# A change to a kernel

A Trainium2 kernel in Tile for eight cores. Each change is traced through the code before it is run; then its result is given, and at the end why.

## The inputs

From the reference program:

~~~python
D_MODEL = 2048
BATCH = 1
SEQ = 256
DEPTH = 2
N_MEM = 256
GRID_W = 64
HEAD_DIM = 128
MIX_WIDTH = D_MODEL
MEM_HEADS = 4
MEM_WIDTH = MEM_HEADS * HEAD_DIM
TOK_WIDTH = MIX_WIDTH - MEM_WIDTH
CHUNK = 128
A_GROUPS = TOK_WIDTH // HEAD_DIM
A_GROUP_DIM = HEAD_DIM
Q_HEADS = TOK_WIDTH // HEAD_DIM
KV_HEADS = 4
Q_PER_KV = Q_HEADS // KV_HEADS
KV_WIDTH = KV_HEADS * HEAD_DIM
Q_BLOCK = 128
ROPE_THETA = 10000.0
ROPE_PAIRS = HEAD_DIM // 4
D_FF = ((8 * D_MODEL // 3 + 255) // 256) * 256
N_MIXERS = 2
N_A = (DEPTH + 1) // 2
N_B = DEPTH // 2
EPS = 1e-6
kernel_name = "hybrid_gmlp_axial_gqa_memory_encoder"
_drawn_inputs = setup_float32
def setup_float32(seed: int = 0) -> dict:
    key = jax.random.key(0)
    ks = jax.random.split(key, 20)
    f32 = jnp.float32
    def nrm(k, shape, fan_in):
        return jax.random.normal(k, shape, f32) * (fan_in ** -0.5)
    def gain(k, shape):
        return 1.0 + 0.02 * jax.random.normal(k, shape, f32)
    return {
        "x": jax.random.normal(ks[0], (BATCH, SEQ, D_MODEL), f32),
        "mem": jax.random.normal(ks[1], (BATCH, N_MEM, D_MODEL), f32),
        "g_mix": gain(ks[2], (DEPTH, D_MODEL)),
        "g_ffn": gain(ks[3], (DEPTH, D_MODEL)),
        "w_in_a": nrm(ks[4], (N_A, D_MODEL, 2 * TOK_WIDTH + MEM_WIDTH), D_MODEL),
        "g_v_a": gain(ks[5], (N_A, TOK_WIDTH)),
        "w_spatial": nrm(ks[6], (N_A, A_GROUPS, CHUNK, CHUNK), CHUNK),
        "b_spatial": 0.02 * jax.random.normal(ks[7], (N_A, A_GROUPS, CHUNK), f32),
        "w_in_b": nrm(ks[8], (N_B, D_MODEL, TOK_WIDTH + 2 * KV_WIDTH + MEM_WIDTH), D_MODEL),
        "g_q_b": gain(ks[9], (N_B, HEAD_DIM)),
        "g_k_b": gain(ks[10], (N_B, HEAD_DIM)),
        "g_mem": gain(ks[11], (DEPTH, D_MODEL)),
        "w_mem_kv": nrm(ks[12], (DEPTH, D_MODEL, 2 * MEM_WIDTH), D_MODEL),
        "g_mq": gain(ks[13], (DEPTH, HEAD_DIM)),
        "g_mk": gain(ks[14], (DEPTH, HEAD_DIM)),
        "w_out": nrm(ks[15], (DEPTH, MIX_WIDTH, D_MODEL), MIX_WIDTH),
        "w_gate_up": nrm(ks[16], (DEPTH, D_MODEL, 2 * D_FF), D_MODEL),
        "w_down": nrm(ks[17], (DEPTH, D_FF, D_MODEL), D_FF),
    }
def setup_float32(seed=0):
    import zlib
    import numpy as np
    out = dict(_drawn_inputs(seed))
    spreads = {}
    factors = {'g_mix': 3.162,
     'g_ffn': 3.025,
     'g_v_a': 4.681,
     'b_spatial': 4.845,
     'g_q_b': 8.0,
     'g_k_b': 8.0,
     'g_mem': 8.0,
     'g_mq': 8.0,
     'g_mk': 8.0}
    for name, (base, spread) in spreads.items():
        noise = np.random.default_rng([zlib.crc32(name.encode()), seed]).standard_normal(out[name].shape)
        drawn = base * np.exp(spread * noise) if base else spread * noise
        out[name] = __import__('jax').numpy.asarray(drawn.astype(out[name].dtype))
    for name, factor in factors.items():
        out[name] = (out[name] * factor).astype(out[name].dtype)
    return out
def setup_inputs():
    return {k: jnp.asarray(v).astype(jnp.bfloat16) for k, v in setup_float32(0).items()}
~~~

## The kernel

This version passes the check below. Parts that the changes do not touch are left out, as marked.

~~~python
import numpy as np
import concourse.bass as bass
from concourse import mybir
from concourse.masks import make_identity
AX = ("core_a", "core_b", "hbm")
GROUPS = [list(range(8))]
BF = mybir.dt.bfloat16
F32 = mybir.dt.float32
H = mybir.dt.float16
AF = mybir.ActivationFunctionType
ALU = mybir.AluOpType
EPS = 1e-6
PACE_US = 2.4
DEP = mybir.DependencyInfo(mybir.DependencyClass.Sync, mybir.DependencyReason.DATA)
D = 2048
# ... lines 16 to 18 left out
FT = ((0, 128), (128, 128), (256, 128), (384, 112), (496, 112), (608, 96))
# ... lines 20 to 38 left out
def kernel(tc, ins, outs):
    nc = tc.nc
    out = outs[0]
    ve, se, te, gp = nc.vector, nc.scalar, nc.tensor, nc.gpsimd
    pid = nc.sync.partition_id()
    j = nc.sync.snap(pid // 2)
    par = nc.sync.snap(pid % 2)
    vpid = nc.vector.partition_id()
    vj = nc.vector.snap(vpid // 2)
    vpar = nc.vector.snap(vpid % 2)
    vp64 = nc.vector.snap(vpar * 64)
    vp128 = nc.vector.snap(vpar * 128)
    vp256 = nc.vector.snap(vpar * 256)
    vq256 = nc.vector.snap(256 - vp256)
# ... lines 53 to 59 left out
    ):
        def mm(name="mm"):
            return mmp.tile([128, 512], F32, name=name, tag="mm")
        def tr(cols=512, dt=H):
            return trp.tile([128, cols], dt, name="tr", tag="tr")
# ... lines 65 to 68 left out
        def wload(out, in_, us=None):
            d = nc.sync.dma_start(out=out, in_=in_)
            if us is None:
                us = 2.0 / 333e3
                for v in out.shape:
                    us *= v
                if 2 * out.shape[-1] < 512:
                    us *= 2
            start = paced[-1][1] if paced else 0.0
            for (_, e, prev) in reversed(paced):
                if e <= start - PACE_US:
                    tc.add_manual_dep(d.ins, prev.ins.name, DEP, reason="pace")
                    break
            while held:
                tc.add_manual_dep(d.ins, held.pop().ins.name, DEP, reason="hold")
            paced.append((start, start + us, d))
            return d
# ... lines 86 to 105 left out
        wa = kview(ins["w_in_a"][0])
        w_in_a = wp.tile([128, 16, 640], BF, name="w_in_a", tag="w_in", bufs=1)
        def load_in_a(k0, k1):
            for (o, n, off) in ((0, 256, pid * 192), (256, 256, pid * 192 + 1536), (512, 128, j * 128 + 3072)):
                d = wload(w_in_a[:, k0:k1, o:o + n], wa[:, k0:k1, bass.ds(off, n)])
# ... lines 111 to 118 stand in the diff
        def load_kv(l):
            t = wp.tile([128, 2, 1024], BF, name=f"w_kv{l}", tag="w_kv", bufs=1)
            for i in range(2):
                wload(t[:, i, :], ins["w_mem_kv"][l][128 * i:128 * i + 128, :])
            return t
        w_kv = [load_kv(0), None]
        def load_wout(l):
            t = wp.tile([128, 16, 256], BF, name=f"w_out{l}", tag="w_out", bufs=1)
            v = t[:].rearrange("p (r s) c -> p r s c", s=2)
            w = ins["w_out"][l]
            if l == 0:
                tok = w[0:1536, :].rearrange("(r s) c -> s r c", s=192)
                for r in (0, 4):
# ... lines 132 to 144 stand in the diff
            o, n = CH[ci]
            t = gu[l].get((ci, kh, gi)) or wp.tile([128, 8, 384], BF, name=f"gu{l}_{ci}{gi}{kh}", tag="gu", bufs=7)
            for k in ks:
                wload(t[:, k:k + 4, 0:n], src[:, 8 * kh + k:8 * kh + k + 4, bass.ds(pid * FL + (gi * FF + o), n)])
            gu[l][ci, kh, gi] = t
        GU = [(ci, gi, kh) for ci in range(2) for gi in range(2) for kh in range(2)]
# ... lines 151 to 161 left out
        ident_h = cp.tile([128, 128], H, name="ident_h")
        ve.tensor_copy(out=ident_h[:], in_=ident[:])
        ident_f = cp.tile([128, 128], F32, name="ident_f")
        ve.tensor_copy(out=ident_f[:], in_=ident[:])
# ... lines 166 to 171 left out
        eps_t = cp.tile([128, 1], F32, name="eps_t")
# ... lines 173 to 175 left out
        def keep(n):
            p = mm()
            for _ in range(n):
                te.matmul(p[:], lhsT=ident[:], rhs=wk[:], start=True, stop=True)
        def power(o, s, w):
            gp.tensor_tensor(out=o, in0=s, in1=neghalf[:, 0:w], op=ALU.pow)
        def sum8(o, in_, n):
# ... lines 183 to 198 stand in the diff
                sem = cc.sems[nsem[0]]
                nsem[0] += 1
                pat = "R p f -> S p R f" if kind == "repeat" else "R p S f -> S p R f"
                inc = cc.remote_dma_broadcast_einops(dst[:], src[:], remote_sem=sem, **{kind: pat})
                cc.wait_inc(sem, inc, acquire=[dst[:]])
            def stats(ev, name, col=128):
                r = ap.tile([128, 1], F32, name=name, bufs=2)
                sum8(r[:], ev[:, :, col], D)
                power(r[:], r[:], 1)
                r2 = ap.tile([128, 1], F32, name=name + "s", bufs=2)
                ve.tensor_scalar(out=r2[:], in0=r[:], scalar1=128.0 ** -0.5, scalar2=None, op0=ALU.mult)
                return r, r2
            def xtile(ev, kt):
                R, i = divmod(kt, 2)
                return ev[:, R, 64 * i:64 * i + 64].bitcast(H)
# ... lines 214 to 216 left out
            def own_stats(own, h, pay_t):
                junk = ap.tile([128, 256], BF, name="junk", bufs=2)
# ... lines 219 to 233 left out
            for h in range(2):
                for jt in range(2):
                    last = ve.tensor_scalar(out=pays[h][1][:, 128 * jt:128 * jt + 128], in0=xp[h][:, 128 * jt:128 * jt + 128],
# ... lines 237 to 240 left out
            gate = load_in_a(4, 8)
# ... lines 242 to 250 left out
            for i in range(2):
                ve.tensor_scalar(out=mgT[:, 0, i, :], in0=mT[:, 256 * i:256 * i + 256], scalar1=gM[:, i:i + 1],
                                 scalar2=None, op0=ALU.mult)
            mss = ap.tile([128, 2], F32, name="mss")
            for h in range(2):
                junk = ap.tile([128, 256], BF, name="junk", bufs=2)
                se.activation(out=junk[:], in_=m_own[:, h, :], func=AF.Square, accum_out=mss[:, h:h + 1])
# ... lines 258 to 264 stand in the diff
                    for i in range(2):
                        te.matmul(ps[n][:], lhsT=mgT[:, l, i, 128 * h:128 * h + 128], rhs=w_kv[l][:, i, 512 * n:512 * n + 512],
# ... lines 267 to 288 stand in the diff
            gcomb = cp.tile([128, 2], F32, name="gcomb")
            p = tr(512, BF)
            te.transpose(p[:, 0:4], rows_q[:], ident[0:4, 0:4])
            te.transpose(p[:, 4:8], rows_f[:], ident[0:4, 0:4])
            gqk_m = cp.tile([128, 4], F32, name="gqk_m")
# ... lines 294 to 308 left out
            rows_v = cp.tile([1, 192], BF, name="rows_v")
            nc.sync.dma_start(out=rows_v[:], in_=ins["g_v_a"][0][bass.ds(pid * 192, 192)].rearrange("(o f) -> o f", o=1))
            ind_d = nc.inline_tensor(np.repeat(np.eye(2, dtype=np.float32), 128, axis=1), name="ind2")
            ind_f = cp.tile([2, 192], F32, name="ind_f")
            nc.sync.dma_start(out=ind_f[:], in_=ind_d[:, bass.ds(par * 64, 192)])
# ... lines 314 to 329 stand in the diff
                if jt == 0:
                    state["pay"] = payload()
                    state["sq"] = ap.tile([128, 2, 128], BF, name="sq", bufs=2)
                pay_t, pay = state["pay"]
                xs = xT[:, jt, 128 * h:128 * h + 128]
                ve.tensor_tensor(out=xs, in0=xs, in1=src, op=ALU.add)
                se.activation(out=state["sq"][:, jt, :], in_=xs, func=AF.Square)
                last = ve.tensor_scalar(out=pay[:, 128 * jt:128 * jt + 128], in0=xs,
                                        scalar1=gT[:, gcol + jt:gcol + jt + 1], scalar2=None, op0=ALU.mult)
                def fin():
                    p = tr(2, F32)
                    for i in range(2):
                        te.matmul(p[:, 0:1], lhsT=state["sq"][:, i, :], rhs=ones[:], start=(i == 0), stop=(i == 1))
                    c = se.activation(out=pay_t[:, 128:129], in_=p[:, 0:1], func=AF.Copy)
                    bcast(ev, pay_t)
                    return c
                return last, fin
            rmem = []
            def mem_take(l):
# ... lines 349 to 360 stand in the diff
                                  accum_out=ss[:, h:h + 1])
# ... lines 362 to 368 stand in the diff
                for h in range(2):
                    ve.tensor_scalar(out=kh[:, h, :], in0=p[:, 256 * h:256 * h + 128], scalar1=rmem[h][0][:],
                                     scalar2=ss[:, h:h + 1], op0=ALU.mult, op1=ALU.mult)
                return kh
            def mem_keys_t(l, kh):
                kmT = ap.tile([128, 2, 128], H, name="kmT", bufs=2)
# ... lines 375 to 380 left out
            def probs(parts, scs, n):
                sm = ap.tile([128, n], F32, name=f"sm{n}", bufs=2)
                nb = ap.tile([128, n], F32, name=f"nb{n}", bufs=2)
                prs = []
                i = 0
                for s, k in parts:
                    ve.tensor_reduce(out=nb[:, i:i + k], in_=s.rearrange("p (a b) -> p a b", a=k),
                                     axis=mybir.AxisListType.X, op=ALU.max)
# ... lines 389 to 395 stand in the diff
                        i += 1
                return prs, sm
            def norm_diag(sm, i):
                dg = ap.tile([128, 128], H, name="dg", bufs=4)
                ve.tensor_scalar(out=dg[:], in0=ident_h[:], scalar1=sm[:, i:i + 1], scalar2=None, op0=ALU.mult)
                return dg
            def out_proj(l, h, gcol, other=None, oat=12):
                state = {}
                for jt in range(2):
                    p = mm()
                    for kt in range(16):
                        R, i = divmod(kt, 2)
                        if other and (jt, kt) == (0, oat):
                            other()
                        te.matmul(p[:, 0:128], lhsT=w_out[l][:, kt, 128 * jt:128 * jt + 128],
                                  rhs=evmix[h][:, R, 128 * i:128 * i + 128], start=(kt == 0), stop=(kt == 15))
                    last = send_x(h, jt, state, gcol, evx[1][h], p[:, 0:128])
                return last
            def gate_up(l, ci, h, ev, r, between=None):
                n = CH[ci][1]
                ps = [mm(), mm()]
                for gi in range(2):
                    if gi and between:
                        between()
# ... lines 420 to 426 stand in the diff
                def send():
                    p = tr()
                    for i in range(3):
                        o, w = FT[3 * ci + i]
                        te.transpose(p[0:w, 128 * i:128 * i + 128], a[:, o - CH[ci][0]:o - CH[ci][0] + w], ident_h[:])
                    if ci == 0:
                        ve.tensor_copy(out=aT[h][0][:], in_=p[:, 0:384])
# ... lines 434 to 440 stand in the diff
                    for R in range(8):
                        yield i, R, FT[3 * ci + i][1]
            def down_x(l, h, jt, ci, p, other=None):
                for n, (i, R, kk) in enumerate(ftiles(ci)):
# ... lines 445 to 494 left out
                junk = ap.tile([128, 256], BF, name="junk", bufs=2)
# ... lines 496 to 510 left out
            junk = ap.tile([128, 128], BF, name="junkv", bufs=1)
# ... lines 512 to 520 left out
            for h in range(2):
                t = tr()
                te.transpose(t[:, 0:128], ub[h][:, 0:128], ident_h[:])
                te.transpose(t[0:64, 128:256], ub[h][:, 128:192], ident_h[:])
                tus.append(t)
            pv = mm()
            te.matmul(pv[:, 0:192], lhsT=row1[:], rhs=rows_v[:], start=True, stop=True)
            keep(6)
# ... lines 529 to 535 stand in the diff
            for h in range(2):
                t = tus[h]
                u = ap.tile([128, 256], H, name="uT", bufs=2)
# ... lines 539 to 541 left out
            mp = [ap.tile([128, 256], H, name="mp", bufs=2) for h in range(2)]
# ... lines 543 to 551 left out
            for h in range(2):
                dg = norm_diag(sm, h)
# ... lines 554 to 563 left out
            for h in range(2):
# ... lines 565 to 575 left out
                last = se.activation(out=mp[h][64:128, 128:256], in_=pm[64:128, 0:128], func=AF.Copy)
# ... lines 577 to 582 left out
            pk1 = [mem_kv(1, 0)]
            last, fin = out_proj(0, 0, 4)
            hold(last)
            load_gu(0, *GU[3], ks=(4,))
            last, fin = out_proj(0, 1, 4, fin)
            hold(last)
# ... lines 589 to 614 stand in the diff
            send()
            warm(AF.Exp)
            st = {}
            down_x(0, 0, 1, 0, pa[1])
            down_x(0, 0, 0, 1, pa[0])
            send_x(0, 0, st, 2, evx[0][0], pa[0][:, 0:128])
            down_x(0, 0, 1, 1, pa[1])
            _, fin = send_x(0, 1, st, 2, evx[0][0], pa[1][:, 0:128])
            st = {}
            for jt in range(2):
                p = mm()
                down_x(0, 1, jt, 0, p, fin if jt == 0 else None)
                down_x(0, 1, jt, 1, p)
# ... lines 628 to 634 stand in the diff
                p = mm()
# ... lines 636 to 829 stand in the diff
            wd[1] = load_wd(1)
            keep(2)
            fin()
            r3 = [stats(evx[1][h], f"rx{h}") for h in range(2)]
            xtok = ap.tile([128, 2, 256], F32, name="xtok", tag="yt")
            def mid1():
                for h in range(2):
                    p = tr(256, F32)
                    for jt in range(2):
                        te.transpose(p[:, 128 * jt:128 * jt + 128], xT[:, jt, 128 * h:128 * h + 128], ident_f[:])
# ... lines 840 to 846 stand in the diff
                evf = evx[0][h][:, :, 0:128].bitcast(BF)
                nc.sync.dma_start(out=out[0, 128 * h:128 * h + 128, :].rearrange("p (r f) -> p r f", r=8), in_=evf)
            send = ffn_up(1, evx[1], r3, mid1)
            p = mm()
# ... lines 851 to 854 left out
            ps = [mm(), mm()]
# ... lines 856 to 861 left out
~~~

## The check

Each version is built for the chip and then run in the instruction-level simulator with its race detector on. The run must end, and the outputs must be finite and agree with the reference within bounds. A version can fail by a data race, a semaphore race, a deadlock, NaN or inf, wrong values, a read of memory that it has not written, or a refusal by the build. The simulator fills memory that was never written with NaN and refuses most reads of bytes that still belong to an earlier tile. Tile gives a tile its slot at its first write; tiles of one tag take their slots in the order in which the code first writes them, while other ready work may be reordered; a deadlock over slots is found when the kernel is built.

## Change 1, to the kernel above

~~~diff
--- before.py
+++ after.py
@@ -111,8 +111,8 @@
             return d
         def load_in_b(t, n0, n1):
             wb = kview(ins["w_in_b"][0])
-            kv = ((384, 128, j * 128 + 1536), (512, 128, j * 128 + 2048))
-            qs = ((0, 256, j * 384 + par * 128), (256, 128, j * 128 + 2560))
+            kv = ((512, 128, j * 128 + 1536), (640, 128, j * 128 + 2048))
+            qs = ((0, 384, j * 384), (384, 128, j * 128 + 2560))
             pieces = [(p, k0) for part in (kv, qs) for k0 in range(0, 16, 4) for p in part]
             for (o, n, off), k0 in pieces[n0:n1]:
                 wload(t[:, k0:k0 + 4, o:o + n], wb[:, k0:k0 + 4, bass.ds(off, n)])
@@ -132,13 +132,12 @@
                     wload(v[:, r:r + 4, 0, :], tok[0:128, r:r + 4])
                 wload(v[0:64, :, 1, :], tok[128:192])
             else:
-                tok = w[0:1536, :].rearrange("(m s) c -> s m c", s=384)
-                vm = t[:].rearrange("p (m e s) c -> p m e s c", e=2, s=2)
-                for e in range(2):
-                    wload(vm[:, :, e, 0, :], tok[256 * e:256 * e + 128])
-                for e in range(2):
-                    wload(vm[0:64, :, e, 1, :], tok[128 + 64 * e:192 + 64 * e])
-            wload(v[64:128, :, 1, :], w[1536:2048, :].rearrange("(r p) c -> p r c", p=64))
+                v4 = t[:].rearrange("p (j g) c -> p j g c", g=4)
+                tok = w[0:1536, :].rearrange("(j g p) c -> p j g c", g=3, p=128)
+                for i in range(4):
+                    wload(v4[:, i, 0:3, :], tok[:, i])
+                wload(v4[:, :, 3, :], w[1536:2048, :].rearrange("(j p) c -> p j c", p=128))
+                return t
             return t
         def load_gu(l, ci, gi, kh, ks=(0, 4)):
             src = kview(ins["w_gate_up"][l])
@@ -183,16 +182,18 @@
             jk = ap.tile([128, 8], F32, name="jk8", bufs=2)
             ve.tensor_tensor_reduce(out=jk[:], in0=in_, in1=ones8[:], scale=1.0 / n, scalar=EPS, op0=ALU.mult, op1=ALU.add,
                                     accum_out=o)
-        evx = [[ap.tile([128, 8, 129], F32, name=f"evx{b}{h}") for h in range(2)] for b in range(2)]
-        evm = [ap.tile([128, 8, 97], F32, name=f"evm{h}") for h in range(2)]
-        eva = [[ap.tile([FT[3 * ci][1], 8, 384], H, name=f"eva{h}{ci}") for ci in range(2)] for h in range(2)]
+        evx0 = ap.tile([128, 2, 8, 129], F32, name="evx0")
+        evx = [[evx0[:, h] for h in range(2)], [ap.tile([128, 8, 129], F32, name=f"evx1{h}") for h in range(2)]]
+        evm = [ap.tile([128, 8, 128], F32, name=f"evm{h}") for h in range(2)]
+        eva = [[ap.tile([128, 8, 384], H, name=f"eva{h}{ci}") for ci in range(2)] for h in range(2)]
         evmix = [e[0][:].rearrange("p r f -> p (r f)")[:, 0:2048].rearrange("p (r f) -> p r f", r=8) for e in eva]
+        xsel = eva[0][1][:].rearrange("p r f -> p (r f)")[:, 0:2048]
         aT = [[ap.tile([FT[3 * ci][1], 384], H, name=f"aT{h}{ci}") for ci in range(2)] for h in range(2)]
         for h in range(2):
             gp.memset(aT[h][1][96:112, 256:384], 0.0)
         evrv = [ap.tile([128, 8, 1], F32, name=f"evrv{h}") for h in range(2)]
         xT = ap.tile([128, 2, 256], F32, name="xT")
-        shared = [t[:] for t in (*evx[0], *evx[1], *evm, *evrv, *eva[0], *eva[1])]
+        shared = [t[:] for t in (evx0, *evx[1], *evm, *evrv, *eva[0], *eva[1])]
         with tc.collective(replica_groups=GROUPS, shared_outs=shared, sems=29) as cc:
             nsem = [0]
             def bcast(dst, src, kind="repeat"):
@@ -258,7 +259,7 @@
             for i in range(2):
                 se.activation(out=mgT[:, 1, i, :], in_=mT[:, 256 * i:256 * i + 256], func=AF.Copy, scale=gM[:, 2 + i:3 + i])
             def mem_kv(l, h, between=None):
-                pk = ap.tile([128, 8, 97], F32, name="pk", tag="pd", bufs=2)
+                pk = ap.tile([128, 8, 128], F32, name="pk", tag="pd", bufs=2)
                 pq = pk[:].bitcast(H).rearrange("p (j q) c -> p j q c", q=2)
                 ps = [mm(), mm()]
                 for n in range(2):
@@ -267,22 +268,29 @@
                                   start=(i == 0), stop=(i == 1))
                 if between:
                     between()
-                c = gp.tensor_copy(out=pk[:, :, 96], in_=mss[:, h:h + 1].to_broadcast([128, 8]))
-                if l == 0 and h == 0:
-                    tc.add_manual_dep(c.ins, gate.ins.name, DEP, reason="the weights first")
+                if l == 0:
+                    c = gp.tensor_copy(out=pk[:, :, 96], in_=mss[:, h:h + 1].to_broadcast([128, 8]))
+                    if h == 0:
+                        tc.add_manual_dep(c.ins, gate.ins.name, DEP, reason="the weights first")
                 k4 = ps[0][:].rearrange("p (j c) -> p j c", j=4)
                 ve.tensor_copy(out=pq[:, :, 0, 0:128], in_=k4)
                 se.activation(out=pq[:, :, 1, 0:128], in_=k4, func=AF.Copy)
+                if l == 1:
+                    v4 = ps[1][:].rearrange("p (j c) -> p j c", j=4)
+                    ve.tensor_copy(out=pq[:, :, 0, 128:256], in_=v4)
+                    se.activation(out=pq[:, :, 1, 128:256], in_=v4, func=AF.Copy)
+                    return pk
                 v4 = ps[1][:].rearrange("p (j q c) -> p j q c", j=4, q=2)
                 if h == 0:
                     ve.tensor_copy(out=pq[:, :, :, 128:192], in_=v4)
                 else:
                     se.activation(out=pq[:, :, :, 128:192], in_=v4, func=AF.Copy)
                 return pk
-            def mem_send(h, pk):
-                bcast(evm[h], pk, "rearrange")
-            for h in range(2):
-                mem_send(h, mem_kv(0, h))
+            def mem_send(l, h, pk):
+                n = 128 if l else 97
+                bcast(evm[h][:, :, 0:n], pk[:, :, 0:n], "rearrange")
+            for h in range(2):
+                mem_send(0, h, mem_kv(0, h))
             for h in range(2):
                 se.activation(out=xT[:, :, 128 * h:128 * h + 128], in_=xp[h][:, 0:256].rearrange("p (a b) -> p a b", a=2),
                               func=AF.Copy)
@@ -314,16 +322,18 @@
             w_out = [load_wout(0), None]
             w_kv[1] = load_kv(1)
             rope_d = nc.inline_tensor(rope_tables(), name="rope_tab")
-            rt = ap.tile([128, 2, 2, 2, 32], F32, name="rt")
+            rt = ap.tile([128, 3, 2, 2, 32], F32, name="rt", tag="yt")
             rows_b = cp.tile([1, 2, 128], BF, name="rows_b")
             nc.sync.dma_start(out=rows_b[:, 0, :], in_=ins["g_q_b"][:, :])
             nc.sync.dma_start(out=rows_b[:, 1, :], in_=ins["g_k_b"][:, :])
             gqk = cp.tile([128, 2, 128], BF, name="gqk")
-            rtab = cp.tile([128, 2, 2, 3, 128], H, name="rtab")
+            rtab = cp.tile([128, 3, 2, 2, 128], H, name="rtab")
             gu = [{}, {}]
             for g in GU[:2]:
                 load_gu(0, *g)
-            wload(rt[:].rearrange("p h a b f -> p h a (b f)"), rope_d[:, :, :].rearrange("(h p) a d -> p h a d", p=128), 0.4)
+            rv_ = rt[:].rearrange("p h a b f -> p h a (b f)")
+            wload(rv_[:, 0:2], rope_d[:, :, :].rearrange("(h p) a d -> p h a d", p=128), 0.4)
+            wload(rv_[:, 2], rope_d[bass.ds(par * 128, 128), :, :], 0.2)
             row1 = cp.tile([1, 128], BF, name="row1")
             ve.memset(row1[:], 1.0)
             def send_x(h, jt, state, gcol, ev, src):
@@ -349,12 +359,13 @@
                 if not rmem:
                     rmem.extend(stats(evm[h], f"rmem{h}", 96) for h in range(2))
                 p = mm()
+                nc_ = 128 if l else 96
                 for h in range(2):
                     for R in range(8):
-                        te.matmul(p[:, 256 * h:256 * h + 192], lhsT=ident_h[:], rhs=evm[h][:, R, 0:96].bitcast(H),
+                        te.matmul(p[:, 256 * h:256 * h + 2 * nc_], lhsT=ident_h[:], rhs=evm[h][:, R, 0:nc_].bitcast(H),
                                   start=(R == 0), stop=(R == 7))
                 ss = ap.tile([128, 2], F32, name="kms", bufs=1)
-                vm = ap.tile([128, 2, 64], H, name="vm", bufs=2)
+                vm = ap.tile([128, 2, 2 * nc_ - 128], H, name=f"vm{l}")
                 junk = ap.tile([128, 256], BF, name="junk", bufs=2)
                 for h in range(2):
                     se.activation(out=junk[:, 0:128], in_=p[:, 256 * h:256 * h + 128], func=AF.Square, scale=rmem[h][1][:],
@@ -362,7 +373,7 @@
                 se.activation(out=ss[:], in_=ss[:], func=AF.Identity, bias=eps_t[:])
                 power(ss[:], ss[:], 2)
                 for h in range(2):
-                    se.activation(out=vm[:, h, :], in_=p[:, 256 * h + 128:256 * h + 192], func=AF.Copy, scale=rmem[h][0][:])
+                    se.activation(out=vm[:, h, :], in_=p[:, 256 * h + 128:256 * h + 2 * nc_], func=AF.Copy, scale=rmem[h][0][:])
                 return p, ss, vm
             def mem_keys(l, p, ss):
                 kh = ap.tile([128, 2, 128], H, name="kmh", bufs=1)
@@ -389,7 +400,7 @@
                     ve.scalar_tensor_tensor(out=nb[:, i:i + k], in0=nb[:, i:i + k], scalar=-1.0, in1=scs[:, i:i + k],
                                             op0=ALU.mult, op1=ALU.mult)
                     for q in range(k):
-                        pr = ap.tile([128, 256], H, name="pr", bufs=6)
+                        pr = ap.tile([128, 256], H, name="pr", bufs=4)
                         se.activation(out=pr[:], in_=s[:, 256 * q:256 * q + 256], func=AF.Exp, scale=scs[:, i:i + 1],
                                       bias=nb[:, i:i + 1], accum_out=sm[:, i:i + 1])
                         prs.append(pr)
@@ -420,7 +431,7 @@
                     for kt in range(16):
                         te.matmul(ps[gi][:, 0:n], lhsT=xtile(ev, kt), rhs=gu[l][ci, kt // 8, gi][:, kt % 8, 0:n],
                                   start=(kt == 0), stop=(kt == 15))
-                s = ap.tile([128, 384], H, name="s", bufs=2)
+                s = ap.tile([128, 384], H, name="s", tag="pd", bufs=2)
                 a = ap.tile([128, 384], H, name="a", bufs=2)
                 se.activation(out=s[:, 0:n], in_=ps[0][:, 0:n], func=AF.Silu, scale=r[0][:])
                 ve.scalar_tensor_tensor(out=a[:, 0:n], in0=ps[1][:, 0:n], scalar=r[0][:], in1=s[:, 0:n], op0=ALU.mult, op1=ALU.mult)
@@ -434,7 +445,7 @@
                     else:
                         ve.tensor_copy(out=aT[h][1][0:112, 0:256], in_=p[0:112, 0:256])
                         se.activation(out=aT[h][1][0:96, 256:384], in_=p[0:96, 256:384], func=AF.Copy)
-                    bcast(eva[h][ci], aT[h][ci])
+                    bcast(eva[h][ci][0:FT[3 * ci][1]], aT[h][ci])
                 return send
             def ftiles(ci):
                 for i in range(3):
@@ -529,7 +540,7 @@
             scq = ssq
             prs, sm = probs([(s[:], 2)], scq, 2)
             for h in range(2):
-                t = ap.tile([128, 192], F32, name="vg", bufs=2)
+                t = ap.tile([128, 192], F32, name="vg", tag="red", bufs=2)
                 ve.tensor_tensor(out=t[:], in0=vg[h][:], in1=pv[:, 0:192], op=ALU.mult)
                 vg[h] = t
             uT = []
@@ -589,26 +600,25 @@
             for g in GU[4:]:
                 load_gu(0, *g)
             wd = [load_wd(0), None]
-            w_in_b = wp.tile([128, 16, 640], BF, name="w_in_b", tag="w_in", bufs=1)
+            w_in_b = wp.tile([128, 16, 768], BF, name="w_in_b", tag="w_in", bufs=1)
             load_in_b(w_in_b, 0, 10)
             pk1.append(mem_kv(1, 1, fin))
             r1 = [stats(evx[1][h], f"rx{h}") for h in range(2)]
             for h in range(2):
-                mem_send(h, pk1[h])
+                mem_send(1, h, pk1[h])
             def mid0():
                 p = mm()
                 te.matmul(p[:, 0:256], lhsT=row1[:], rhs=rows_b[:].rearrange("o a d -> o (a d)"), start=True, stop=True)
                 ve.tensor_copy(out=gqk[:].rearrange("p a d -> p (a d)"), in_=p[:, 0:256])
-                for i in range(3):
-                    g4 = gqk[:, i // 2, :].rearrange("p (b s f) -> p b s f", b=2, s=2)
-                    for h in range(2):
-                        c4 = rtab[:, h, 0, i, :].rearrange("p (b s f) -> p b s f", b=2, s=2)
-                        s4 = rtab[:, h, 1, i, :].rearrange("p (b s f) -> p b s f", b=2, s=2)
-                        for s_ in range(2):
-                            ve.tensor_tensor(out=c4[:, :, s_, :], in0=rt[:, h, 0], in1=g4[:, :, s_, :], op=ALU.mult)
-                        ve.scalar_tensor_tensor(out=s4[:, :, 0, :], in0=rt[:, h, 1], scalar=-1.0, in1=g4[:, :, 1, :],
-                                                op0=ALU.mult, op1=ALU.mult)
-                        ve.tensor_tensor(out=s4[:, :, 1, :], in0=rt[:, h, 1], in1=g4[:, :, 0, :], op=ALU.mult)
+                for h, i in ((0, 0), (1, 0), (2, 0), (2, 1)):
+                    g4 = gqk[:, 0 if h == 2 else 1, :].rearrange("p (b s f) -> p b s f", b=2, s=2)
+                    c4 = rtab[:, h, 0, i, :].rearrange("p (b s f) -> p b s f", b=2, s=2)
+                    s4 = rtab[:, h, 1, i, :].rearrange("p (b s f) -> p b s f", b=2, s=2)
+                    for s_ in range(2):
+                        ve.tensor_tensor(out=c4[:, :, s_, :], in0=rt[:, h, 0], in1=g4[:, :, s_, :], op=ALU.mult)
+                    ve.scalar_tensor_tensor(out=s4[:, :, 0, :], in0=rt[:, h, 1], scalar=-1.0, in1=g4[:, :, 1, :],
+                                            op0=ALU.mult, op1=ALU.mult)
+                    ve.tensor_tensor(out=s4[:, :, 1, :], in0=rt[:, h, 1], in1=g4[:, :, 0, :], op=ALU.mult)
             send = ffn_up(0, evx[1], r1, mid0)
             pa = [mm(), mm()]
             down_x(0, 0, 0, 0, pa[0])
@@ -628,7 +638,6 @@
                 last, finB = send_x(1, jt, st, 2, evx[0][1], p[:, 0:128])
             hold(last)
             load_in_b(w_in_b, 10, 16)
-            rx2 = [stats(evx[0][0], "rx0")]
             kT = ap.tile([128, 2, 128], H, name="kT")
             vt = ap.tile([128, 2, 128], H, name="vt")
             def z_kv(h, others={}):
@@ -636,194 +645,190 @@
                 for kt in range(16):
                     if kt in others:
                         others[kt]()
-                    te.matmul(p[:, 0:256], lhsT=xtile(evx[0][h], kt), rhs=w_in_b[:, kt, 384:640], start=(kt == 0), stop=(kt == 15))
+                    te.matmul(p[:, 0:256], lhsT=xtile(evx[0][h], kt), rhs=w_in_b[:, kt, 512:768], start=(kt == 0), stop=(kt == 15))
                 return p
-            def z_q(h, others={}):
+            def z_q(q, others={}):
                 p = mm()
                 for kt in range(16):
                     if kt in others:
                         others[kt]()
-                    te.matmul(p[:, 0:384], lhsT=xtile(evx[0][h], kt), rhs=w_in_b[:, kt, 0:384], start=(kt == 0), stop=(kt == 15))
+                    te.matmul(p[:, 0:256], lhsT=xsel[:, 128 * kt:128 * kt + 128], rhs=w_in_b[:, kt, 256 * q:256 * q + 256],
+                              start=(kt == 0), stop=(kt == 15))
                 return p
-            def rope(h, y, i0, i1, yt):
+            rx2 = ap.tile([128, 2, 2], F32, name="rx2")
+            def stats1(h):
+                sum8(rx2[:, h, 0:1], evx0[:, h, :, 128], D)
+                power(rx2[:, h, 0:1], rx2[:, h, 0:1], 1)
+                ve.tensor_scalar(out=rx2[:, h, 1:2], in0=rx2[:, h, 0:1], scalar1=128.0 ** -0.5, scalar2=None, op0=ALU.mult)
+            def rope(h, y, n, out):
+                yt = ap.tile([128, 2, 128 * n], H, name=f"yt{n}", bufs=3 - n)
                 yr, t2 = yt[:, 0], yt[:, 1]
-                ve.tensor_tensor(out=yr.rearrange("p a b -> p (a b)"), in0=y,
-                                 in1=rtab[:, h, 0, i0:i1, :].rearrange("p a b -> p (a b)"), op=ALU.mult)
+                ve.tensor_tensor(out=yr, in0=y, in1=rtab[:, h, 0, 0:n, :].rearrange("p a b -> p (a b)"), op=ALU.mult)
                 y4 = y.rearrange("p (b s f) -> p b s f", s=2, f=32)
-                t4 = t2.rearrange("p i (b s f) -> p (i b) s f", s=2, f=32)
-                s4 = rtab[:, h, 1, i0:i1, :].rearrange("p i (b s f) -> p (i b) s f", s=2, f=32)
+                t4 = t2.rearrange("p (b s f) -> p b s f", s=2, f=32)
+                s4 = rtab[:, h, 1, 0:n, :].rearrange("p i (b s f) -> p (i b) s f", s=2, f=32)
                 for s_ in range(2):
                     ve.tensor_tensor(out=t4[:, :, s_, :], in0=y4[:, :, 1 - s_, :], in1=s4[:, :, s_, :], op=ALU.mult)
+                ve.tensor_tensor(out=out, in0=yr, in1=t2, op=ALU.add)
             def elem_k(h, p):
-                r, r2 = rx2[h]
+                r, r2 = rx2[:, h, 0:1], rx2[:, h, 1:2]
                 sk = ap.tile([128, 1], F32, name="ssk", bufs=2)
                 junk = ap.tile([128, 256], BF, name="junk", bufs=2)
-                se.activation(out=junk[:, 0:128], in_=p[:, 0:128], func=AF.Square, scale=r2[:], accum_out=sk[:])
+                se.activation(out=junk[:, 0:128], in_=p[:, 0:128], func=AF.Square, scale=r2, accum_out=sk[:])
                 se.activation(out=sk[:], in_=sk[:], func=AF.Identity, bias=eps_t[:])
                 power(sk[:], sk[:], 1)
-                yt = ap.tile([128, 2, 1, 128], H, name="yk")
-                rope(h, p[:, 0:128], 2, 3, yt)
-                se.activation(out=vt[:, h, :], in_=p[:, 128:256], func=AF.Copy, scale=r[:])
-                qk = ap.tile([128, 3, 128], H, name="qk", bufs=2)
-                ve.tensor_tensor(out=yt[:, 0, 0, :], in0=yt[:, 0, 0, :], in1=yt[:, 1, 0, :], op=ALU.add)
-                ve.tensor_scalar(out=qk[:, 2, :], in0=yt[:, 0, 0, :], scalar1=r[:], scalar2=sk[:], op0=ALU.mult, op1=ALU.mult)
-                return qk
-            def rope_q(h, qr, qk):
-                yt = ap.tile([128, 2, 2, 128], H, name="yt", tag="yq", bufs=2)
-                rope(h, qr[:, 0:256], 0, 2, yt)
-                ve.tensor_tensor(out=qk[:, 0:2, :], in0=yt[:, 0], in1=yt[:, 1], op=ALU.add)
+                kk = ap.tile([128, 128], H, name="kk", bufs=2)
+                rope(h, p[:, 0:128], 1, kk[:])
+                se.activation(out=vt[:, h, :], in_=p[:, 128:256], func=AF.Copy, scale=r)
+                ve.tensor_scalar(out=kk[:], in0=kk[:], scalar1=r, scalar2=sk[:], op0=ALU.mult, op1=ALU.mult)
+                return kk
+            def trans_k(h, kk):
+                t = tr()
+                te.transpose(t[:, 0:128], kk[:], ident_h[:])
+                ve.tensor_copy(out=kT[:, h, :], in_=t[:, 0:128])
             def raw_q(p):
-                qr = ap.tile([128, 384], H, name="qr", bufs=2)
-                se.activation(out=qr[:], in_=p[:, 0:384], func=AF.Copy)
+                qr = ap.tile([128, 256], H, name="qr", bufs=2)
+                se.activation(out=qr[:], in_=p[:, 0:256], func=AF.Copy)
                 return qr
-            def squares(h, qr, cs, ss=None):
-                ss = ss or ap.tile([128, 3], F32, name="ssq3", bufs=2)
+            def rope_q(q, qr):
+                qk = ap.tile([128, 256], H, name="qk", bufs=2)
+                n = 2 - q
+                rope(2, qr[:, 0:128 * n], n, qk[:, 0:128 * n])
+                return [qk[:, 0:128], (qk, qr)[q][:, 128:256]]
+            def squares(qr):
+                ss = ap.tile([128, 2], F32, name="ssq2", bufs=2)
                 junk = ap.tile([128, 256], BF, name="junk", bufs=2)
-                for c in cs:
-                    se.activation(out=junk[:, 0:128], in_=qr[:, 128 * c:128 * c + 128], func=AF.Square, scale=rx2[h][1][:],
-                                  accum_out=ss[:, c:c + 1])
-                if cs[-1] == 2:
-                    se.activation(out=ss[:], in_=ss[:], func=AF.Identity, bias=eps_t[:])
-                    power(ss[:], ss[:], 3)
+                for c in range(2):
+                    sl = qr[:, 128 * c:128 * c + 128]
+                    ve.tensor_tensor_reduce(out=junk[:, 0:128], in0=sl, in1=sl, scale=rr[:], scalar=EPS, op0=ALU.mult,
+                                            op1=ALU.add, accum_out=ss[:, c:c + 1])
+                power(ss[:], ss[:], 2)
                 return ss
-            def q_scale(h, ss):
-                sc = ap.tile([128, 3], F32, name="sc3", bufs=2)
-                ve.tensor_scalar(out=sc[:], in0=ss[:], scalar1=rx2[h][1][:], scalar2=None, op0=ALU.mult)
-                return sc
-            def trans_k(h, qk):
+            def trans_q(qk):
                 t = tr()
-                te.transpose(t[:, 0:128], qk[:, 2, :], ident_h[:])
-                ve.tensor_copy(out=kT[:, h, :], in_=t[:, 0:128])
-            def trans_q(h, qk, qm):
-                t = tr()
-                te.transpose(t[:, 0:128], qk[:, 0, :], ident_h[:])
-                te.transpose(t[:, 128:256], qk[:, 1, :], ident_h[:])
-                te.transpose(t[:, 256:384], qm[:], ident_h[:])
-                qT = ap.tile([128, 3, 128], H, name="qT", bufs=2)
-                se.activation(out=qT[:].rearrange("p a b -> p (a b)"), in_=t[:, 0:384], func=AF.Copy)
+                for i in range(2):
+                    te.transpose(t[:, 128 * i:128 * i + 128], qk[i], ident_h[:])
+                qT = ap.tile([128, 2, 128], H, name="qT", bufs=2)
+                se.activation(out=qT[:].rearrange("p a b -> p (a b)"), in_=t[:, 0:256], func=AF.Copy)
                 return qT
-            def scores(qT):
-                s, s2 = mm(), mm()
+            def scores(q, qT):
+                s = mm()
                 for i in range(2):
-                    te.matmul(s[:, 256 * i:256 * i + 256], lhsT=qT[:, i, :], rhs=kT[:].rearrange("p a b -> p (a b)"),
+                    keys = kmT1 if (q, i) == (1, 1) else kT
+                    te.matmul(s[:, 256 * i:256 * i + 256], lhsT=qT[:, i, :], rhs=keys[:].rearrange("p a b -> p (a b)"),
                               start=True, stop=True)
-                te.matmul(s2[:, 0:256], lhsT=qT[:, 2, :], rhs=kmT1[:].rearrange("p a b -> p (a b)"), start=True, stop=True)
-                return s, s2
-            def maxes(parts, scf):
-                nb = ap.tile([128, 3], F32, name="nb3", bufs=2)
-                i = 0
-                for s, k in parts:
-                    ve.tensor_reduce(out=nb[:, i:i + k], in_=s.rearrange("p (a b) -> p a b", a=k),
-                                     axis=mybir.AxisListType.X, op=ALU.max)
-                    if i == 0:
-                        sc = scf()
-                    ve.scalar_tensor_tensor(out=nb[:, i:i + k], in0=nb[:, i:i + k], scalar=-1.0, in1=sc[:, i:i + k],
-                                            op0=ALU.mult, op1=ALU.mult)
-                    i += k
-                return nb, sc
-            def exps(parts, sc, nb):
-                sm = ap.tile([128, 3], F32, name="sm3", bufs=2)
+                return s
+            def maxes(s, ss):
+                nb = ap.tile([128, 2], F32, name="nb2b", bufs=2)
+                ve.tensor_reduce(out=nb[:], in_=s[:].rearrange("p (a b) -> p a b", a=2), axis=mybir.AxisListType.X, op=ALU.max)
+                sc = ap.tile([128, 2], F32, name="sc2", bufs=2)
+                ve.tensor_scalar(out=sc[:], in0=ss[:], scalar1=rsel[:, 0, 1:2], scalar2=None, op0=ALU.mult)
+                ve.scalar_tensor_tensor(out=nb[:], in0=nb[:], scalar=-1.0, in1=sc[:], op0=ALU.mult, op1=ALU.mult)
+                return sc, nb
+            def exps(s, sc, nb):
+                sm = ap.tile([128, 2], F32, name="sm2b", bufs=2)
                 prs = []
-                for s, k in parts:
-                    for q in range(k):
-                        i = len(prs)
-                        pr = ap.tile([128, 256], H, name="pr", bufs=6)
-                        se.activation(out=pr[:], in_=s[:, 256 * q:256 * q + 256], func=AF.Exp, scale=sc[:, i:i + 1],
-                                      bias=nb[:, i:i + 1], accum_out=sm[:, i:i + 1])
-                        prs.append(pr)
+                for i in range(2):
+                    pr = ap.tile([128, 256], H, name="pr", bufs=4)
+                    se.activation(out=pr[:], in_=s[:, 256 * i:256 * i + 256], func=AF.Exp, scale=sc[:, i:i + 1],
+                                  bias=nb[:, i:i + 1], accum_out=sm[:, i:i + 1])
+                    prs.append(pr)
                 return prs, sm
             def norm_t(prs, sm):
                 ve.reciprocal(out=sm[:], in_=sm[:])
-                pa, pb = tr(512, F32), tr(512, F32)
-                for i in range(3):
+                pa = tr(512, F32)
+                for i in range(2):
                     dg = norm_diag(sm, i)
                     for kc in range(2):
-                        o = (pa, pb)[i // 2][:, 256 * (i % 2) + 128 * kc:256 * (i % 2) + 128 * kc + 128]
-                        te.matmul(o, lhsT=prs[i][:, 128 * kc:128 * kc + 128], rhs=dg[:], start=True, stop=True)
-                pT = ap.tile([128, 3, 2, 128], H, name="pT3", bufs=2)
-                se.activation(out=pT[:, 2].rearrange("p a b -> p (a b)"), in_=pb[:, 0:256], func=AF.Copy)
-                return pT, pa
-            def norm_copy(pT, pa):
-                ve.tensor_copy(out=pT[:, 0].rearrange("p a b -> p (a b)"), in_=pa[:, bass.ds(vp256, 256)])
-                ve.tensor_copy(out=pT[:, 1].rearrange("p a b -> p (a b)"), in_=pa[:, bass.ds(vq256, 256)])
-                return pT
-            def values(pT):
+                        o = 256 * kc + 128 * i
+                        te.matmul(pa[:, o:o + 128], lhsT=prs[i][:, 128 * kc:128 * kc + 128], rhs=dg[:], start=True, stop=True)
+                return pa
+            def values(q, pT):
                 p = mm()
-                for kc in range(2):
-                    te.matmul(p[:, 0:128], lhsT=vt[:, kc, :], rhs=pT[:, 0, kc, :], start=(kc == 0), stop=(kc == 1))
-                for kc in range(2):
-                    te.matmul(p[64:128, 128:256], lhsT=vm1[:, kc, :], rhs=pT[:, 2, kc, :], start=(kc == 0), stop=(kc == 1))
-                for kc in range(2):
-                    te.matmul(p[0:64, 128:256], lhsT=vh[:, kc, :], rhs=pT[:, 1, kc, :], start=(kc == 0), stop=(kc == 1))
+                for a, b, v in ((0, 256, vt),) if q == 0 else ((0, 128, vt), (128, 256, vm1)):
+                    for kc in range(2):
+                        te.matmul(p[:, a:b], lhsT=v[:, kc, :], rhs=pT[:, 256 * kc + a:256 * kc + b], start=(kc == 0), stop=(kc == 1))
                 return p
-            def send_mix(h, p):
-                mp = ap.tile([128, 256], H, name="mp", bufs=2)
-                if h == 0:
-                    last = ve.tensor_copy(out=mp[:], in_=p[:, 0:256])
-                else:
-                    last = se.activation(out=mp[:], in_=p[:, 0:256], func=AF.Copy)
-                bcast(evmix[h], mp)
-                return last
+            stats1(0)
             pk0 = z_kv(0, {4: finB})
             w_out[1] = load_wout(1)
             for g in GU[:4]:
                 load_gu(1, *g)
             k0 = elem_k(0, pk0)
             kp1, ks1, vm1 = mem_take(1)
-            rx2.append(stats(evx[0][1], "rx1"))
+            stats1(1)
+            rsel = ap.tile([128, 1, 2], F32, name="rsel")
+            half = bass.ds(vpar, 1)
+            ve.tensor_copy(out=xsel.bitcast(F32).rearrange("p (o r f) -> p o r f", o=1, r=8), in_=evx0[:, half, :, 0:128])
             trans_k(0, k0)
             kh1 = mem_keys(1, kp1, ks1)
+            ve.tensor_copy(out=rsel[:], in_=rx2[:, half, :])
+            rr = ap.tile([128, 1], F32, name="rr")
+            ve.tensor_tensor(out=rr[:], in0=rsel[:, 0, 1:2], in1=rsel[:, 0, 1:2], op=ALU.mult)
             pk1 = z_kv(1)
             k1 = elem_k(1, pk1)
             late = {}
             def mid_k():
                 late["kmT"] = mem_keys_t(1, kh1)
-                late["vh"] = ap.tile([128, 2, 64], H, name="vh")
-                ve.tensor_copy(out=late["vh"][:], in_=vt[:, :, bass.ds(vp64, 64)])
-            pq0 = z_q(0, {10: mid_k})
-            kmT1, vh = late["kmT"], late["vh"]
+                trans_k(1, k1)
+            pq0 = z_q(0, {14: mid_k})
+            kmT1 = late["kmT"]
             qr0 = raw_q(pq0)
-            rope_q(0, qr0, k0)
-            ss0 = squares(0, qr0, (0, 1, 2))
-            def mid_t():
-                trans_k(1, k1)
+            qk0 = rope_q(0, qr0)
+            ss0 = squares(qr0)
             def mid_q():
-                late["qT"] = trans_q(0, k0, qr0[:, 256:384])
+                late["qT"] = trans_q(qk0)
             def mid_s():
-                late["s"] = scores(late["qT"])
-            pq1 = z_q(1, {2: mid_t, 8: mid_q, 12: mid_s})
+                late["s"] = scores(0, late["qT"])
+            pq1 = z_q(1, {8: mid_q, 14: mid_s})
             s0 = late["s"]
-            parts0 = [(s0[0][:], 2), (s0[1][:, 0:256], 1)]
-            nb0, sc0 = maxes(parts0, lambda: q_scale(0, ss0))
+            sc0, nb0 = maxes(s0, ss0)
             qr1 = raw_q(pq1)
-            rope_q(1, qr1, k1)
-            prs0 = exps(parts0, sc0, nb0)
-            r2 = rx2[1][1]
-            rr = ap.tile([128, 1], F32, name="rr")
-            ve.tensor_tensor(out=rr[:], in0=r2[:], in1=r2[:], op=ALU.mult)
-            ss1 = ap.tile([128, 3], F32, name="ssq3", bufs=2)
-            junk = ap.tile([128, 256], BF, name="junk", bufs=2)
-            for c in range(3):
-                sl = qr1[:, 128 * c:128 * c + 128]
-                ve.tensor_tensor_reduce(out=junk[:, 0:128], in0=sl, in1=sl, scale=rr[:], scalar=EPS, op0=ALU.mult,
-                                        op1=ALU.add, accum_out=ss1[:, c:c + 1])
-            power(ss1[:], ss1[:], 3)
-            qT1 = trans_q(1, k1, qr1[:, 256:384])
-            s1 = scores(qT1)
-            nt0 = norm_t(*prs0)
-            parts1 = [(s1[0][:], 2), (s1[1][:, 0:256], 1)]
-            nb1, sc1 = maxes(parts1, lambda: q_scale(1, ss1))
-            keep(4)
-            p0 = values(norm_copy(*nt0))
-            prs1 = exps(parts1, sc1, nb1)
-            send_mix(0, p0)
+            prs0 = exps(s0, sc0, nb0)
+            qk1 = rope_q(1, qr1)
+            ss1 = squares(qr1)
+            qT1 = trans_q(qk1)
+            pa0 = norm_t(*prs0)
+            s1 = scores(1, qT1)
+            pT0 = ap.tile([128, 512], H, name="pT3", bufs=2)
+            se.activation(out=pT0[:], in_=pa0[:], func=AF.Copy)
+            sc1, nb1 = maxes(s1, ss1)
+            keep(2)
+            p0 = values(0, pT0)
+            prs1 = exps(s1, sc1, nb1)
+            mp0 = ap.tile([128, 256], H, name="mp", bufs=2)
+            ve.tensor_copy(out=mp0[:], in_=p0[:, 0:256])
+            bcast(evmix[0], mp0)
             warm(AF.Silu)
             keep(2)
-            pT1 = norm_copy(*norm_t(*prs1))
-            p1 = values(pT1)
-            send_mix(1, p1)
-            last, fin = out_proj(1, 0, 6)
-            last, fin = out_proj(1, 1, 6, fin, 0)
+            pa1 = norm_t(*prs1)
+            pT1 = ap.tile([128, 512], H, name="pT3", bufs=2)
+            ve.tensor_copy(out=pT1[:, 0:256], in_=pa1[:, 0:256])
+            se.activation(out=pT1[:, 256:512], in_=pa1[:, 256:512], func=AF.Copy)
+            p1 = values(1, pT1)
+            mp1 = ap.tile([128, 256], H, name="mp", bufs=2)
+            se.activation(out=mp1[:], in_=p1[:, 0:256], func=AF.Copy)
+            bcast(evmix[1], mp1)
+            wo = w_out[1][:].rearrange("p (j g) c -> p j g c", g=4)
+            po = [mm(), mm()]
+            for jt in range(2):
+                for n in range(8):
+                    j4, e = divmod(n, 2)
+                    te.matmul(po[jt][:, 0:256].rearrange("p (h t) -> p h t", h=2), lhsT=wo[:, j4, e, 128 * jt:128 * jt + 128],
+                              rhs=evmix[0][:, 2 * j4:2 * j4 + 2, 128 * e:128 * e + 128], start=(n == 0), stop=False)
+            fin = None
+            for h in range(2):
+                st = {}
+                for jt in range(2):
+                    if h and jt:
+                        fin()
+                    for n in range(8):
+                        j4, e = divmod(n, 2)
+                        te.matmul(po[jt][:, 128 * h:128 * h + 128], lhsT=wo[:, j4, 2 + e, 128 * jt:128 * jt + 128],
+                                  rhs=evmix[1][:, 2 * j4 + h, 128 * e:128 * e + 128], start=False, stop=(n == 7))
+                    last, fin_ = send_x(h, jt, st, 6, evx[1][h], po[jt][:, 128 * h:128 * h + 128])
+                    if jt:
+                        fin = fin_
             hold(last)
             for g in GU[4:]:
                 load_gu(1, *g)
@@ -840,7 +845,7 @@
                     ve.tensor_copy(out=xtok[:, h, :], in_=p[:])
             def finish(h, p, c0, c1):
                 n = (c1 - c0) // 2
-                fo = ap.tile([128, n], F32, name=f"fo{n}", bufs=2)
+                fo = ap.tile([128, n], F32, name=f"fo{n}", tag="mp", bufs=2)
                 ve.tensor_tensor(out=fo[:].bitcast(BF), in0=p[:, 0:c1 - c0], in1=xtok[:, h, c0:c1], op=ALU.add)
                 bcast(evx[0][h][:, :, c0 // 2:c1 // 2], fo)
             def store(h):
~~~

### Trace

1. The diff, hunk by hunk.
 - `load_in_b`: column offsets 512/640 for K and V, 0:384 and 384:512 for Q; tile `w_in_b`.
 - `load_wout`: the `else` branch is rewritten and ends in its own `return t`; the line `wload(v[64:128, :, 1, :], w[1536:2048, :]...)` that followed both branches is deleted.
 - Shared tiles: `evx0` joins two tiles, `evm` grows to 128 columns, `eva` to 128 partitions, `xsel` aliases `eva[0][1]`.
 - `mem_kv`/`mem_send`/`mem_take`: layer 1 carries all 128 V columns and no statistic.
 - `rt` gets a third table and tag `yt`; `rtab` is reshaped.
 - `pr` bufs 6 to 4; `s` to tag `pd`; `vg` to tag `red`; `fo` to tag `mp`.
 - `eva` broadcast is sliced to `FT[3*ci][1]` partitions.
 - Layer 1 attention and its output projection are rewritten per query half.

2. `load_in_b`. `pieces` holds kv 4 x 2 = 8 and qs 4 x 2 = 8, 16 in all; the calls take 0:10 and 10:16. Columns: 0:384 Q, 384:512 memory Q, 512:640 K, 640:768 V, which is all of the 768 columns. `z_kv` reads 512:768, and `z_q(q)` reads 256q:256q+256, so q=0 takes heads 0 and 1, q=1 takes head 2 and the memory query. Every byte read is loaded.

3. `load_wout(1)`. `v4` is (j g) with g=4. `wload(v4[:, i, 0:3, :], tok[:, i])` for i=0..3 fills g 0..2, and `v4[:, :, 3, :]` takes rows 1536:2048. All 16 column tiles on 128 partitions are written, and `wo[:, j4, e]` and `wo[:, j4, 2 + e]` read them as head pairs and memory. That branch closes.

4. `load_wout(0)`. After the change the `l == 0` branch consists of `wload(v[:, r:r + 4, 0, :], tok[0:128, r:r + 4])` for r=0 and r=4, then `wload(v[0:64, :, 1, :], tok[128:192])`, then `return t`. With `v = t[:].rearrange("p (r s) c -> p r s c", s=2)`, the even kt (0, 2, ..., 14) are written on all 128 partitions, while the odd kt (1, 3, ..., 15) are written on partitions 0:64 only. Does anything still write partitions 64:128 of odd kt? The former writer was the deleted line with `w[1536:2048, :]`, which stood at the outer indentation and served both branches. The printed context of the hunk shows no replacement in the first branch; the new memory load sits inside `else`.

5. Who reads those bytes? `out_proj(0, 0, 4)` runs kt 0..15 with `lhsT=w_out[l][:, kt, 128 * jt:128 * jt + 128]`. First trip kt=0: fully loaded. Second trip kt=1: partitions 64:128 of the stationary operand are unwritten. Middle kt=7 and last kt=15: the same. The slice covers all 128 partitions, so nothing skips the missing half. `w_out` is created as `w_out = [load_wout(0), None]`, the layer-0 tile of the printed code with tag `w_out`, bufs=1, and layer 1's tile comes much later, so no earlier `w_out` tile can have filled the slot. The moving operand does hold memory-head data in those rows: `mp[h][64:128, 128:256]` is written and broadcast to `evmix`. The product therefore consumes unwritten weights on every core, on every schedule. Finding: a read of never written SBUF, which the simulator holds as NaN.

6. Shared tiles. `bcast(eva[h][ci][0:FT[3 * ci][1]], aT[h][ci])` matches the 112 partitions of `aT[h][1]` and the 128 of `aT[h][0]`. `evx[0][h] = evx0[:, h]` is a slice that later code indexes the same way. Could a peer's layer-1 `eva[0][1]` write land while `xsel` is still read? That send needs all cores' `evx[1]`, each needing all `evmix[1]`, including this core's `mp1`, which follows `z_q(1)`, the last reader of `xsel`. The chain orders it.

7. `xsel` copy. `xsel.bitcast(F32)` is 1024 words, viewed as 1 x 8 x 128, equal to `evx0[:, half, :, 0:128]`. The source spans both halves dynamically, and both were received before. Finite fp16 pairs cannot form an fp32 NaN, since an upper half with all eight exponent bits set would itself be an fp16 NaN.

8. Memory K/V. Layer 0 writes fp16 columns 0:192 plus word 96 and sends 97 words: covered. Layer 1 writes 0:256 fp16, which is 128 words, and sends 128: covered. `rmem` is cached in `mem_take(0)`'s time, so dropping the layer-1 statistic loses nothing. `vm{l}` is 2*nc_-128 wide: 64 or 128, matching `p[:, 256h+128:256h+2*nc_]`.

9. Tags. `pk` for layer 1 is sent by `mem_send(1, h, pk1[h])` before `ffn_up` first writes `s`, so two `pd` slots suffice in the printed order. `fo` of at most 128 words equals the 512 bytes of `mp`. Layer 1 needs two `pr` per half, four in all. Other users of `yt` and `red` would be in lines left out; no verdict rests on them.

10. Rope tables. `rtab` entries (0,0), (1,0), (2,0), (2,1) are written; `rope(h, ..., 1, ...)` reads index 0 for h 0 and 1, and `rope(2, ..., n)` reads at most 0 and 1. Closed. `rt[:, 2]` is loaded by the second `wload` from `par * 128`.

11. Attention. `norm_t` writes at `256*kc + 128*i`, and `values` reads `pT[:, 256*kc + a:256*kc + b]`, consistent. The two groups of `values(1)` run one after the other in the bank, so the second start clears no bits that the first still needs.

12. `po`. The first matmul of each `po[jt]` covers 256 columns with start at n=0, then both 128-column halves accumulate without start. The Trainium skill's PSUM page says that such a matmul adds where the bit is set; the start group set bits on all 256 columns, so by the bits alone the sums are right. `fin` is called for h=0 inside h=1, jt=1, and h=1's remains for the later `fin()`.

13. Space. `w_in` grows 4096 bytes, `evm` 1984 and `pk` 1984, against `pr` -1024, `s` -1536 and others; the total cannot be formed from the printed lines.

14. Weighing. Step 4's lost load is certain and is met in layer 0, before any of the layer-1 code runs. The trace found no other fault; some places rest on lines left out. The unwritten half of the first odd `w_out[0]` tile, kt=1, is read by the second matmul of `out_proj(0, 0, 4)`. The forecast is a failure as a read of memory never written; the NaN it would spread is the consequence of that read.

Verdict before the run: it reads memory that it has not written, or goes out of bounds (chance of passing: 3 in 100).

### Result

The version read memory that it had not written, or went out of bounds.

~~~text
concourse.bass_interp.WorkerFailure: Worker process crashed during simulation: 1 (exit code 1), 2 (exit code 1), 3 (exit code 1), 4 (exit code 1), 5 (exit code 1), 8 (exit code 1)
Worker 1 raised RuntimeError: Attempt to read data for sbuf tensor w_out0_293 (id: 63) accessed memory that's partially uninitialized
(The other workers' errors are in this exception's `raised`, and on stderr.)
~~~

## Why change 1 failed

Another version passed the same check. Against the failing version:

~~~diff
--- before.py
+++ after.py
@@ -131,6 +131,7 @@
                 for r in (0, 4):
                     wload(v[:, r:r + 4, 0, :], tok[0:128, r:r + 4])
                 wload(v[0:64, :, 1, :], tok[128:192])
+                wload(t[64:128].rearrange("p (r s) c -> p r s c", s=2)[:, :, 1, :], w[1536:2048, :].rearrange("(r p) c -> p r c", p=64))
             else:
                 v4 = t[:].rearrange("p (j g) c -> p j g c", g=4)
                 tok = w[0:1536, :].rearrange("(j g p) c -> p j g c", g=3, p=128)
@@ -810,12 +811,13 @@
             se.activation(out=mp1[:], in_=p1[:, 0:256], func=AF.Copy)
             bcast(evmix[1], mp1)
             wo = w_out[1][:].rearrange("p (j g) c -> p j g c", g=4)
-            po = [mm(), mm()]
-            for jt in range(2):
-                for n in range(8):
-                    j4, e = divmod(n, 2)
-                    te.matmul(po[jt][:, 0:256].rearrange("p (h t) -> p h t", h=2), lhsT=wo[:, j4, e, 128 * jt:128 * jt + 128],
-                              rhs=evmix[0][:, 2 * j4:2 * j4 + 2, 128 * e:128 * e + 128], start=(n == 0), stop=False)
+            po = [[mm() for jt in range(2)] for h in range(2)]
+            for h in range(2):
+                for jt in range(2):
+                    for n in range(8):
+                        j4, e = divmod(n, 2)
+                        te.matmul(po[h][jt][:, 0:128], lhsT=wo[:, j4, e, 128 * jt:128 * jt + 128],
+                                  rhs=evmix[0][:, 2 * j4 + h, 128 * e:128 * e + 128], start=(n == 0), stop=False)
             fin = None
             for h in range(2):
                 st = {}
@@ -824,9 +826,9 @@
                         fin()
                     for n in range(8):
                         j4, e = divmod(n, 2)
-                        te.matmul(po[jt][:, 128 * h:128 * h + 128], lhsT=wo[:, j4, 2 + e, 128 * jt:128 * jt + 128],
+                        te.matmul(po[h][jt][:, 0:128], lhsT=wo[:, j4, 2 + e, 128 * jt:128 * jt + 128],
                                   rhs=evmix[1][:, 2 * j4 + h, 128 * e:128 * e + 128], start=False, stop=(n == 7))
-                    last, fin_ = send_x(h, jt, st, 6, evx[1][h], po[jt][:, 128 * h:128 * h + 128])
+                    last, fin_ = send_x(h, jt, st, 6, evx[1][h], po[h][jt][:, 0:128])
                     if jt:
                         fin = fin_
             hold(last)
~~~

The deleted line `wload(v[64:128, :, 1, :], w[1536:2048, :].rearrange("(r p) c -> p r c", p=64))` stood after the `if`/`else` and served both layers. The change puts a memory load only into `else`. For `load_wout(0)` the remaining loads fill even `kt` tiles on all 128 partitions, through `tok[0:128, r:r + 4]`, and odd ones on partitions 0:64, through `tok[128:192]`. Partitions 64:128 of the eight odd tiles stay unwritten.

`out_proj(0, 0, 4)` then takes `lhsT=w_out[l][:, kt, 128 * jt:128 * jt + 128]` over all 128 partitions; its second trip, kt=1, is the first to touch the gap. The message names `w_out0_293` as partially uninitialized; that the reader is this matmul is likely, since no instruction is named. The rule, that a version can fail by a read of never written bytes, comes from the check and the message.

The added `wload(t[64:128].rearrange(...)[:, :, 1, :], w[1536:2048, :]...)` writes exactly those bytes and cures the fault. The split of `po` into four tiles does not bear on this message.

A chip would be harmed, by the code: the rows of `mp[h][64:128, 128:256]` would be multiplied by whatever SBUF held instead of the memory rows of `w_out`. Not run.

The trace in hindsight. The forecast was right, by the real cause. Steps 4 and 5 decided it: the outer load was lost for layer 0, and kt=1 reads the gap.

Step 9 is false in "Other users of `yt` and `red` would be in lines left out": `xtok`, with `tag="yt"`, is printed. Its bound on `fo` holds: `xtok[:, h, c0:c1]` has at most 256 columns, so `fo` has at most 128 words of 4 bytes, and `mp` is 256 elements of 2 bytes.

Step 14 is false in "before any of the layer-1 code runs": `pk1 = [mem_kv(1, 0)]`, which the change alters for layer 1, stands before `out_proj(0, 0, 4)`. The forecast does not rest on that.

Step 12 closed the sums of `po`; the result does not settle it, since the passing version replaced those lines too. Step 9's slots and step 10's tables lie in lines that the passing version keeps, so its pass supports them in the simulator. Step 13 formed no total; this version was built and reached simulation, so space sufficed.

To carry over. When a statement after an `if`/`else` is moved into one arm, list for the other arm every partition and column that its readers cover, and find the write of each.
